# A change to a kernel

A Trainium2 kernel in Tile. Each change is traced through the code before it is run; then its result is given, and at the end why.

## The inputs

From the reference program:

~~~python
D_MODEL = 1024
BATCH = 1
SEQ = 512
DEPTH = 2
CHUNK = 64
Q_BLOCK = 128
RMS_EPS = 1e-6
ROPE_THETA = 500000.0
MLA_ROPE_THETA = 10000.0
MACARON_WEIGHT = 0.5
N_MOD = 9
D_FF = 2816
FOX_HEADS = 8
FOX_HD = 64
FOX_GATE_BIAS = 3.0
DSA_HEADS = 8
DSA_HD = 64
DSA_ROT = DSA_HD // 4
IDX_HEADS = 4
IDX_HD = 64
IDX_ROT = IDX_HD // 4
DSA_TOPK_MAX = 256
MLA_HEADS = 8
MLA_NOPE = 128
MLA_ROPE = 64
MLA_V = 128
MLA_Q_LORA = 384
MLA_KV_LORA = 256
MLA_DOWN = MLA_Q_LORA + MLA_KV_LORA + MLA_ROPE
HYB_SIZES = (FOX_HEADS * FOX_HD, FOX_HEADS * FOX_HD, FOX_HEADS * FOX_HD, FOX_HEADS,
             DSA_HEADS * DSA_HD, DSA_HEADS * DSA_HD, DSA_HEADS * DSA_HD,
             IDX_HEADS * IDX_HD, IDX_HEADS, IDX_HD)
HYB_IN = sum(HYB_SIZES)
HYB_OUT = FOX_HEADS * FOX_HD + DSA_HEADS * DSA_HD
N_EVEN = (DEPTH + 1) // 2
N_ODD = DEPTH // 2
DEPTH_2 = 1
ATTN_GROUPS = ((128, 1), (512, 4), (2048, 16))
N_ATTN_GROUPS = len(ATTN_GROUPS)
HEADS_PER_GROUP = 6
HEAD_DIM = 64
SSD_CONV = 4
def setup_inputs(seed=0):
    out = dict(first_inputs(seed))
    for name, value in second_inputs(seed + 1).items():
        if name != "x":
            out[name + "_2"] = value
    return out
def setup_inputs(seed=0):
    import zlib
    import numpy as np
    out = dict(_drawn_inputs(seed))
    spreads = {}
    factors = {'norm_g': 5.323,
     'fox_b_f': 3.7,
     'mla_q_norm': 8.0,
     'mla_kv_norm': 8.0,
     'rel_bias_2': 8.0,
     'ln1_g_2': 3.216,
     'b_gate_2': 8.0,
     'ssd_conv_b_2': 4.394,
     'ssd_norm_w_2': 6.08,
     'ln2_g_2': 4.465,
     'ffn_conv_b_2': 4.56,
     'final_g_2': 25.507,
     'ssd_d_2': 37.02}
    for name, (base, spread) in spreads.items():
        noise = np.random.default_rng([zlib.crc32(name.encode()), seed]).standard_normal(out[name].shape)
        drawn = base * np.exp(spread * noise) if base else spread * noise
        out[name] = __import__('jax').numpy.asarray(drawn.astype(out[name].dtype))
    for name, factor in factors.items():
        out[name] = (out[name] * factor).astype(out[name].dtype)
    return out
~~~

## The kernel

This version passes the check below. Parts that the changes do not touch are left out, as marked.

~~~python
import math
from contextlib import ExitStack
import numpy as np
import concourse.bass as bass
import concourse.tile as tile
from concourse import mybir
F32 = mybir.dt.float32
F32R = mybir.dt.float32r
BF16 = mybir.dt.bfloat16
I32 = mybir.dt.int32
AF = mybir.ActivationFunctionType
OP = mybir.AluOpType
AX = mybir.AxisListType
PSUM = bass.MemoryType.PSUM
P = 128
T = 512
D = 1024
KD = D // P
# ... lines 19 to 22 left out
NEG = -1e30
TILE_NS = 5200.0
def _n_outer(nk0, nk1, nn0, nn1):
    return [(k, n) for n in range(nn0, nn1) for k in range(nk0, nk1)]
def _k_outer(nk, n0, n1):
# ... lines 28 to 33 stand in the diff
        self.nt = -(-len(blocks) // 8)
        self.base = 0
    def pack(self, inputs):
        m = np.asarray(self.matrix(inputs))
        k, n = m.shape
        b = m.reshape(k // P, P, n // P, P)
        out = np.zeros((self.nt * 8, P, P), np.float32)
        out[:len(self.blocks)] = b[[x[0] for x in self.blocks], :, [x[1] for x in self.blocks], :]
        return np.ascontiguousarray(out.reshape(self.nt, 8, P, P).transpose(0, 2, 1, 3)).reshape(self.nt, P, 8 * P)
HY_IQ, HY_FQ, HY_FK, HY_FV, HY_DQ, HY_DK, HY_DV = 1, 3, 7, 11, 15, 19, 23
def hyb_matrix(i):
    w = i["hyb_w_in"][0]
    o = np.cumsum([0, 512, 512, 512, 8, 512, 512, 512, 256, 4, 64])
# ... lines 47 to 55 stand in the diff
    kr = w[:, 640:][:, MLA_ROT]
    return np.concatenate([w[:, :640], kr, kr], 1)
def mla_up_matrix(i):
    uq = i["mla_w_uq"][0].reshape(384, 8, 192)
    ukv = i["mla_w_ukv"][0].reshape(256, 8, 256)
# ... lines 61 to 70 left out
MLA_G = 18
def _mla_blocks():
    out = []
    for g in range(4):
        out += [(3 + k, 12 + 4 * g + 2 + n) for k in range(2) for n in range(2)]
        out += _n_outer(0, 3, 3 * g, 3 * g + 3)
        out += _n_outer(3, 5, 12 + 4 * g, 12 + 4 * g + 2)
# ... lines 78 to 87 left out
def linears():
    out = []
    def ffn(tag, gate_up, down, first=2):
        gu = _first(KD, [x for f in range(first) for x in (f, NF + f)])
        for f in range(first, NF):
            gu += [(k, f) for k in range(KD)] + [(k, NF + f) for k in range(KD)]
        half = HF * 2 * KD
        out.append(Linear(tag + "u0", gate_up, gu[:half]))
        out.append(Linear(tag + "d0", down, _n_outer(0, HF, 0, KD)))
        out.append(Linear(tag + "u1", gate_up, gu[half:]))
        out.append(Linear(tag + "d1", down, _n_outer(HF, NF, 0, KD)))
    def f1(l, j):
        ffn(f"f{l}{j}", lambda i: np.concatenate([i["ffn_w_gate"][l, j], i["ffn_w_up"][l, j]], 1),
# ... lines 101 to 107 stand in the diff
    out.append(Linear("mg", mla_up_matrix, _mla_blocks()))
    out.append(Linear("mo", lambda i: i["mla_w_out"][0], _n_outer(0, KD, 0, KD)))
    f1(1, 1)
    o = np.cumsum([0, 1152, 1152, 1152, 1024, 1024, 1536, 16, 3072])
    def cols(a, b):
# ... lines 113 to 119 left out
    gate_out = [x for c in range(KD) for x in _n_outer(0, KD, c, c + 1) + _n_outer(0, KD, KD + c, KD + c + 1)]
    out.append(Linear("po", cols(o[3], o[4]), _first(KD, range(4)) + _n_outer(0, KD, 4, KD)))
    out.append(Linear("xb", xbc, _n_outer(0, KD, 0, 13)))
    out.append(Linear("pw", lambda i: i["pool_w_2"][0].reshape(D, 256),
                      [(2 * g + k, n) for g in range(4) for n in range(2) for k in range(2)]))
    out.append(Linear("gb", gated(1, "w_b_2"), gate_out))
    out.append(Linear("zz", cols(o[4], o[5]), _n_outer(0, KD, 0, KD)))
    out.append(Linear("gc", gated(2, "w_c_2"), _ahead(gate_out)))
    out.append(Linear("av", lambda i: np.concatenate([i["w_in_2"][0][:, o[2]:o[2] + 384], np.zeros((D, P), np.float32)], 1),
                      _k_outer(KD, 0, 4)))
    for g in range(3):
        def at(i, g=g):
            w = i["w_in_2"][0]
            c = [w[:, o[j] + 64 * (6 * n + 2 * g):o[j] + 64 * (6 * n + 2 * g) + P] for j in (0, 1) for n in range(3)]
            c += [w[:, o[2] + 64 * (6 * n + 2 * g):o[2] + 64 * (6 * n + 2 * g) + P] for n in (1, 2)]
            return np.concatenate(c, 1)
        out.append(Linear(f"at{g}", at, _k_outer(KD, 6, 8) + _n_outer(0, KD, 0, 6)))
    wa = lambda i: np.concatenate([i["w_a_2"][0], np.zeros((D - 384, D), np.float32)], 0)
    out.append(Linear("ga", lambda i: np.concatenate([cols(o[7], o[7] + D)(i), wa(i)], 1),
                      [x for what, c in GA_ORDER
                       for x in (_n_outer(0, KD, c, c + 1) if what == "g" else _n_outer(0, 3, KD + c, KD + c + 1))]))
    out.append(Linear("wo", lambda i: i["w_o_2"][0], _n_outer(0, KD, 0, KD)))
    ffn("c", lambda i: i["ffn_w_up_2"][0], lambda i: i["ffn_w_down_2"][0])
    return out
def _rows(x, at, n=P):
    out = np.zeros(n, np.float32)
    out[at:at + len(x)] = x
# ... lines 147 to 175 left out
    for at, n, top, limit, step, every in ((0, RA, 255, 128, 1, 1), (RA, RB, 127, 127, 4, 1), (RA + RB, RB, 127, 127, 4, 4)):
# ... lines 177 to 183 left out
def constants():
# ... lines 185 to 188 left out
    def rope(theta, rot, half):
        f = np.exp(-math.log(theta) * 2.0 * np.arange(rot // 2) / rot).astype(np.float32)
        out = np.zeros((P, 2), np.float32)
        for r in range(P):
            a = r % 64
            if rot == 64:
                a = MLA_ROT[a]
            if a < rot:
                out[r] = f[a % (rot // 2)], -1.0 if a < rot // 2 else 1.0
        return out
# ... lines 199 to 213 left out
class Norm:
    def __init__(self, k, h, a, sh, inner, pool=None):
        self.k, self.h, self.a, self.sh, self.inner = k, h, a, sh, inner
        self.ssq = [k.big.tile([P, T], F32, name="ssq")]
        if inner:
            self.ssq.append(pool.tile([P, T], F32, name="ssq1"))
        self.rows = self.ssq
        self.X = None
        self.state = {}
    def add(self, c, sl):
        nc = self.k.nc
        for i, ssq in enumerate(self.ssq):
            kw = {"scale": self.inner(c)} if i else {}
# ... lines 227 to 240 left out
        self.R = k.t()
# ... lines 242 to 260 left out
    def u(self, sl, upto):
# ... lines 262 to 265 left out
        def first(c):
# ... lines 267 to 314 left out
class K:
# ... lines 316 to 318 left out
        self.tc, self.nc, self.dr, self.ctx = tc, tc.nc, dr, ctx
        self.lin = {}
# ... lines 321 to 328 left out
    def pool(self, name, bufs=1, space=None, ctx=None):
        kw = {} if space is None else {"space": space}
        return (ctx or self.ctx).enter_context(self.tc.tile_pool(name=name, bufs=bufs, **kw))
    def setup(self):
        nc = self.nc
        self.cst = self.pool("cst")
        self.wp = self.pool("wp", bufs=self.NRAW)
# ... lines 336 to 338 left out
        self.tiny = self.pool("tiny", bufs=8)
        self.ps = self.pool("ps", bufs=3, space=PSUM)
        self.qs = self.pool("qs", bufs=5, space=PSUM)
        self.ctx.enter_context(self.tc.manual_schedule())
        self.vcol, n = {}, 0
        for name, (c, _) in vectors().items():
# ... lines 345 to 348 left out
        self.ones = self.cst.tile([P, 32], F32, name="ones")
# ... lines 350 to 354 left out
        self.ident = self.const("ident")
# ... lines 356 to 360 left out
        self.chunk = self.const("chunk", BF16)
    def const(self, name, dt=F32, pool=None):
        a, n = self.ccol[name]
        t = (pool or self.cst).tile([P, n], dt, name="c_" + name + str(dt)[-2:])
        self.nc.gpsimd.dma_start(t, self.dr["cst"][:, a:a + n])
        return t
    def v(self, name, c, n=1):
        o = self.vcol[name] + c
        return self.vec[:, o:o + n]
    def vc(self, name, off=0):
        return lambda c: self.v(name, off + c)
    def t(self, shape=(P, T), dt=F32):
        return self.tmp.tile(list(shape), dt, name="t")
    def s(self, n=1):
        return self.tiny.tile([P, n], F32, name=f"s{n}")
    def pm(self):
        return self.ps.tile([P, T], F32, name="pm")
    def pq(self):
        return self.qs.tile([P, T], F32, name="pq")
# ... lines 380 to 382 left out
        t = self.wp.tile([P, 8 * P], F32, name="wraw")
# ... lines 384 to 409 left out
    def use(self, lin, b):
        self.advance(lin.base + b // 8)
    def blk(self, lin, b, n=1):
        g = lin.base + b // 8
        while self.split <= g:
            self._split()
        hi, lo = self.spl[g]
        s = slice((b % 8) * P, (b % 8 + n) * P)
        return hi[:, s], lo[:, s]
    def mm3(self, out, w, x, first, last):
        mm = self.nc.tensor.matmul
        mm(out, w[0], x[0], start=first, stop=False)
        mm(out, w[0], x[1], start=False, stop=False)
        mm(out, w[1], x[0], start=False, stop=last)
    def chain(self, lin, b0, xs, out):
        n = len(xs)
        for i, x in enumerate(xs):
            self.use(lin, b0 + i)
            self.mm3(out, self.blk(lin, b0 + i), x, i == 0, i == n - 1)
            if i % 4 == 3 and i < n - 1:
                yield TILE_NS / 2
        yield TILE_NS / 8 * (n - (n - 1) // 4 * 4)
    def tokens(self, lin, b0, X, ks, outs, n):
        mm = self.nc.tensor.matmul
        for i, k in enumerate(ks):
            b = b0 + i * (4 if n == 3 else n)
            self.use(lin, b)
            w = self.blk(lin, b, n)
            first, last = i == 0, i == len(ks) - 1
            for j, (out, t) in enumerate(outs):
                x = (X[0][:, k, t], X[1][:, k, t])
                mm(out, x[0], w[0], start=first and (n > 2 or j % 2 == 0), stop=False)
                mm(out, x[1], w[0], start=False, stop=False)
                mm(out, x[0], w[1], start=False, stop=last and (n > 2 or j % 2 == 1))
            yield len(outs) * n * TILE_NS / 32
# ... lines 445 to 454 left out
    def side(self, gen, rate=1.0):
        s = [gen, rate, 0.0]
        self.sides.append(s)
        return s
    def join(self, s):
        for _ in s[0]:
            pass
        if s in self.sides:
            self.sides.remove(s)
    def hi_lo(self, hi, lo, src):
        nc = self.nc
        nc.scalar.activation(hi, src, AF.Copy)
        nc.vector.tensor_tensor(lo, src, hi.bitcast(F32), op=OP.subtract)
# ... lines 468 to 485 left out
        R = self.t()
# ... lines 487 to 490 left out
    def colsum(self, p, at, x, sl):
        w = (sl.stop - sl.start) // 4
        for q in range(4):
            self.nc.tensor.matmul(p[32 * q:32 * q + 32, at:at + w], self.ones, x[:, sl.start + q * w:sl.start + q * w + w],
                                  start=True, stop=True, tile_position=(0, 32 * q))
# ... lines 496 to 501 left out
    def spread(self, R, r, m):
        self.nc.vector.tensor_tensor(R[:, :32 * m].rearrange("p (a b) -> p a b", b=32),
                                     self.i32[:, :32 * m].rearrange("p (a b) -> p a b", b=32),
                                     r[:, :, None].to_broadcast([P, m, 32]), op=OP.mult)
    def along(self, pb, at, R, r0, w):
        for q in range(4):
            self.nc.tensor.matmul(pb[:, at + q * w:at + q * w + w], self.selq[:, q * P:q * P + P], R[:, r0:r0 + w],
# ... lines 509 to 522 left out
    def scaled(self, n, src, r, a, sh, dst):
        nc = self.nc
        us = {}
        def first(c):
            if c < n and c not in us:
                us[c] = q = self.t()
                nc.vector.tensor_tensor(q, src(c), r, op=OP.mult)
                if sh is None:
                    nc.scalar.activation(q, q, AF.Copy, scale=a(c))
                else:
                    nc.scalar.activation(q, q, AF.Identity, scale=a(c), bias=sh(c))
        for c in range(n):
            first(c)
            first(c + 1)
            hi, lo = dst(c)
            nc.scalar.activation(hi, us[c], AF.Copy)
            first(c + 2)
# ... lines 540 to 551 stand in the diff
        def tick(ns_):
            for x in todo:
                x[0] -= ns_
            while todo and todo[0][0] <= 0:
                todo.pop(0)[1]()
        def flush():
            while todo:
                todo.pop(0)[1]()
        def half(sl, c):
            po = self.pm()
            for i in range(nk):
                self.use(lin, (c if sl is HALF[1] else n0) * nk + (i if sl is HALF[1] else 0))
                self.mm3(po[:, sl], self.blk(lin, c * nk + i), (xs[i][0][:, sl], xs[i][1][:, sl]), i == 0, i == nk - 1)
                if c == n0 and i == 4:
                    while self.split < min(len(self.order), self.low + self.NSPL):
                        self._split()
                tick(327)
            resid(c, po, sl)
            nm.add(c, sl)
        A, B = HALF
        for c in range(n0, KD):
            half(A, c)
        todo += [[3000, lambda: nm.stats(0)], [6600, lambda: nm.row(0)],
                 [6600, (lambda: nm.more(0)) if head is None else (lambda: nm.u(A, 1))]]
        for c in range(n0, KD):
            half(B, c)
        flush()
        if head is None:
            nm.stats(1)
            nm.row(1)
            nm.more(1)
            return
        hl, b0 = head
        X = nm.X
        out = [self.pq(), self.pq(), self.pq(), self.pm()]
        todo += [[3600, lambda: nm.stats(1)], [7000, lambda: nm.row(1)], [7000, lambda: nm.u(B, 1)]]
        for j, sl in enumerate(HALF):
            for k in range(KD):
                nm.u(sl, k + 1)
                if j == 0 and k >= 6:
                    flush()
                    nm.u(B, k - 4)
                for i in range(4):
                    self.use(hl, b0 + (4 * k + i if j else 0))
                    self.mm3(out[i][:, sl], self.blk(hl, b0 + 4 * k + i), (X[0][:, k, sl], X[1][:, k, sl]),
# ... lines 597 to 601 left out
    def swiglu(self, tag, X, h, gate, nm, head):
        nc = self.nc
        with ExitStack() as st:
            hp = self.pool("hid" + tag, ctx=st)
            def resid(c, po, sl):
                nc.vector.scalar_tensor_tensor(h[:, c, sl], po[:, sl], gate(c), h[:, c, sl], op0=OP.mult, op1=OP.add)
            for half in range(2):
                H = (hp.tile([P, HF, T], F32R, name="hhi"), hp.tile([P, HF, T], F32R, name="hlo"))
                lin = self.lin[f"{tag}u{half}"]
                xs = self.xk(X, range(KD))
# ... lines 612 to 627 left out
                if half == 0:
                    for c in range(KD):
                        po = self.pm()
# ... lines 631 to 682 left out
    def begin(self):
# ... lines 684 to 687 left out
        nm = Norm(self, h, self.modg(0, 0), self.mod(0, 0), None)
# ... lines 689 to 708 left out
        lin = self.lin["f00u0"]
        X = nm.X = self.new_x()
        for c in range(KD):
# ... lines 712 to 722 left out
            for i in range(8):
                self.use(lin, 8 * c + i)
                self.mm3(out[i], self.blk(lin, 8 * c + i), (nm.X[0][:, c, :], nm.X[1][:, c, :]), c == 0, c == KD - 1)
        self.quad = out
        self.X = nm.X
        return h
    def rope_tables(self, j):
# ... lines 730 to 735 left out
        yield TILE_NS
        nc.vector.tensor_scalar(ang, ang, self.rope_c[:, 2 * j:2 * j + 1], None, op0=OP.mult)
        yield TILE_NS
# ... lines 739 to 744 left out
        for dst, quarter in ((self.rs, 0.0), (self.rc, 0.25)):
# ... lines 746 to 748 left out
            yield TILE_NS
# ... lines 750 to 752 left out
            yield TILE_NS
# ... lines 754 to 757 left out
            nc.scalar.activation(dst, r, AF.Sin)
            yield TILE_NS
        nc.vector.tensor_scalar(self.rs, self.rs, self.rope_c[:, 2 * j + 1:2 * j + 2], None, op0=OP.mult)
        yield TILE_NS
    ROT8 = [(x + 8) % 16 if x < 16 else x for x in range(32)]
    ROT16 = [(x + 16) % 32 for x in range(32)]
    def rope(self, dst, src, mask, n=P):
        nc = self.nc
        sw = self.t()
        nc.vector.stream_shuffle(sw[:n], src, mask=mask)
        a = self.t()
# ... lines 769 to 785 stand in the diff
            nc.vector.scalar_tensor_tensor(d[R], d[R], 1.0 / c, q[R], op0=OP.add, op1=OP.mult)
# ... lines 787 to 797 stand in the diff
                    L[i, e] = self.pq()
                    logits(u, e, L[i, e], nk)
                for e in range(2):
                    PP[i, e] = self.pp.tile([P, T], F32, name="pp")
                    soft(u, e, L.pop((i, e)), PP[i, e], nk)
            if 0 <= i - 1 < n:
                u, nk = units[i - 1]
                for e in range(2):
                    pt = self.pq()
                    p = PP.pop((i - 1, e))
                    for j in range(nk):
                        nc.tensor.transpose(pt[:, j * P:j * P + P], p[:, j * P:j * P + P], self.ident)
                    PT[i - 1, e] = self.pt.tile([P, T], F32, name="pt")
                    nc.scalar.activation(PT[i - 1, e][:, :nk * P], pt[:, :nk * P], AF.Copy)
            if 0 <= i - 2 < n:
                u, nk = units[i - 2]
                po = self.pq()
                pts = [PT.pop((i - 2, e)) for e in range(2)]
                for j in range(nk):
                    for e in range(2):
                        o = po[64 * e:64 * e + 64, :P] if width == 64 else po[:, e * P:e * P + P]
                        kw = {"tile_position": (0, 64 * e)} if width == 64 else {}
                        if width == 64:
                            nc.tensor.matmul(o, value(u, e, j), pts[e][:, j * P:j * P + P],
                                             start=j == 0, stop=j == nk - 1, **kw)
                if width != 64:
                    for e in range(2):
                        for j in range(nk):
                            nc.tensor.matmul(po[:, e * P:e * P + P], value(u, e, j), pts[e][:, j * P:j * P + P],
                                             start=j == 0, stop=j == nk - 1)
                done(u, po)
            yield ns
    def soft_rows(self, p, src, mx, scale, n):
        nc = self.nc
        b, l = self.s(), self.s()
# ... lines 833 to 839 stand in the diff
        with st:
# ... lines 841 to 910 stand in the diff
        for b in range(1, 4):
            n = (b + 1) * P
            sc = mp.tile([P, n], F32, name=f"selb{b}")
# ... lines 914 to 920 stand in the diff
                if hh == 0:
                    nc.vector.tensor_scalar(sc, r[:, :n], w, None, op0=OP.mult)
                else:
                    nc.vector.scalar_tensor_tensor(sc, r[:, :n], w, sc, op0=OP.mult, op1=OP.add)
                yield 2 * TILE_NS / 4
            nc.vector.memset(sc[0:64, n - 64:n], NEG)
            for k in range(16):
                nc.vector.max(m8, sc)
                nc.vector.match_replace(out=sc, in_to_replace=m8, in_values=sc, imm_value=-3e38)
                if k % 2:
# ... lines 931 to 965 stand in the diff
            nc.vector.reduce_max(mx, p[:, :nk * P], axis=AX.X)
# ... lines 967 to 982 stand in the diff
            nc.vector.tensor_tensor_reduce(pp[:, :n], p[:, :n], selb[u[1]][:, :n], op0=OP.add, op1=OP.max,
                                           scale=1.0, scalar=-3e38, accum_out=mx)
# ... lines 985 to 996 stand in the diff
            mp = self.pool("mix", ctx=st)
            gp = self.pool("grp", bufs=2, ctx=st)
            self.pp = self.pool("pp", bufs=3, ctx=st)
            self.pt = self.pool("pt", bufs=3, ctx=st)
            lin = self.lin["md"]
            xs = self.xk(X, range(KD))
            raw = mp.tile([P, KD, T], F32, name="o")
            kr = mp.tile([P, T], F32, name="kr")
            p, self.quad = self.quad, None
            ssq = None
            for c in range(6):
                if c >= 4:
                    p.append(self.pm())
                    yield from self.chain(lin, 8 * c, xs, p[c])
                if c == 5:
                    self.rope(kr, p[c], self.ROT16)
                    break
                nc.scalar.activation(raw[:, c, :], p[c], AF.Copy)
# ... lines 1015 to 1019 left out
            X = self.new_x()
# ... lines 1021 to 1023 left out
            o = mp.tile([P, KD, T], F32, name="o")
            G = {}
            done_units = [0]
            def project():
                lin = self.lin["mg"]
                for g in range(4):
                    while g >= 2 and done_units[0] < 4 * (g - 1):
                        yield TILE_NS
                    b0 = MLA_G * g
# ... lines 1033 to 1036 left out
                    p = [self.pm(), self.pm()]
                    yield from self.tokens(lin, b0, X, (3, 4), [
                        (p[t // 2][:, t % 2 * 256:t % 2 * 256 + 256], slice(t * P, t * P + P)) for t in range(4)], 2)
                    for c in range(2):
                        nc.scalar.activation(vt[:, 2 * c:2 * c + 2, :].rearrange("p a b -> p (a b)"), p[c], AF.Copy)
# ... lines 1042 to 1055 left out
            def logits(u, e, p, nk):
# ... lines 1057 to 1066 left out
            def soft(u, e, p, pp, nk):
                mx = self.s()
                nc.vector.reduce_max(mx, p[:, :nk * P], axis=AX.X)
                self.soft_rows(pp, p[:, :nk * P], mx, 192 ** -0.5, nk * P)
            XO = []
            def done(u, po):
                g, b = u
                done_units[0] += 1
                nc.vector.tensor_copy(o[:, 2 * g:2 * g + 2, b * P:b * P + P],
                                      po[:, :2 * P].rearrange("p (a b) -> p a b", b=P))
                if done_units[0] == 14:
                    self.advance(self.lin["mo"].base)
                    XO.extend(self.new_x())
                    for c in range(6):
                        self.hi_lo(XO[0][:, c, :], XO[1][:, c, :], o[:, c, :])
                if done_units[0] == 16:
                    for c in range(6, 8):
                        self.hi_lo(XO[0][:, c, :], XO[1][:, c, :], o[:, c, :])
            units = [((g, b), b + 1) for g in range(4) for b in range(4)]
# ... lines 1086 to 1091 left out
    def second(self, X, h, nm, head):
        nc = self.nc
        self.dram = self.pool("dram", space=bass.MemoryType.DRAM)
        keep = self.dram.tile([P, KD, T], F32, name="keep")
# ... lines 1096 to 1099 left out
        rows = self.toeplitz_rows()
        xs = self.xk(X, range(KD))
        def gate(j, c, p):
# ... lines 1103 to 1105 left out
        def merge(c, g, p, first=False):
# ... lines 1107 to 1111 left out
        with ExitStack() as st:
            sp = self.pool("ssd", ctx=st)
# ... lines 1114 to 1141 left out
            for c in range(KD):
# ... lines 1143 to 1145 left out
                p0 = self.pm()
# ... lines 1147 to 1152 left out
            for c in range(13):
                p0 = self.pm()
# ... lines 1155 to 1169 left out
            for c in range(KD):
                g = c // 2
                p0 = self.pm()
# ... lines 1173 to 1184 left out
            for c in range(KD):
                p0, p1 = self.pm(), self.pm()
# ... lines 1187 to 1197 left out
            for c in range(KD):
                p0 = self.pm()
# ... lines 1200 to 1213 left out
            gs = []
            for c in range(KD + 1):
                if c < KD:
                    p0 = self.pm()
# ... lines 1218 to 1223 left out
        with ExitStack() as st:
            ap = self.pool("att", ctx=st)
            gp = self.pool("att2", bufs=2, ctx=st)
            pp = self.pool("attp", bufs=8, ctx=st)
# ... lines 1228 to 1236 left out
            for g in range(3):
# ... lines 1238 to 1247 left out
                for c in range(6):
                    p0 = self.pm()
# ... lines 1250 to 1257 left out
            gs = []
            ng = 0
            for what, c in GA_ORDER:
                p0 = self.pm()
                if what == "g":
                    yield from self.chain(self.lin["ga"], ng, xs, p0)
                    ng += KD
                    gs.append(gap.tile([P, T], F32, name="ga"))
# ... lines 1266 to 1272 left out
        X = self.new_x()
# ... lines 1274 to 1279 left out
        PHASE[0] = 'wo'
        lin = self.lin["wo"]
        def resid(c, po, sl):
            nc.vector.tensor_tensor(h[:, c, sl], h[:, c, sl], po[:, sl], op=OP.add)
        self.h = h
        yield from self.bridge((lin, KD, self.xk(X, range(KD)), resid, 4), nm(), head)
    def ssd(self, sp, sp2, xb, dtx):
        nc = self.nc
        R = slice(0, 16)
# ... lines 1289 to 1297 left out
        one = self.t()
# ... lines 1299 to 1308 left out
        rows = self.dram.tile([16, T], F32, name="acs")
        nc.gpsimd.dma_start(rows, acs[R])
        yield TILE_NS
        tri = self.const("tri", F32, sp)
# ... lines 1313 to 1320 left out
        for c in range(4):
            s = slice(c * P, c * P + P)
            for g in range(2):
# ... lines 1324 to 1345 left out
                O = sp.tile([P, 8, P], F32, name="O")
# ... lines 1347 to 1359 left out
                for i in range(4):
                    for e in range(2):
                        k = 2 * i + e
                        o = py[64 * e:64 * e + 64, i * P:i * P + P]
                        nc.tensor.matmul(o, xd[:, 64 * k:64 * k + 64], E[:, k, :], start=True, stop=c == 0,
                                         tile_position=(0, 64 * e))
# ... lines 1366 to 1387 left out
        rows = self.dram.tile([6, n], F32, name="relrow")
# ... lines 1389 to 1419 left out
        R = [slice(0, 64), slice(64, 128)]
        M = gp.tile([P, 2, 4, 2], F32, name="M")
        L = gp.tile([P, 2, 4, 2], F32, name="L")
        pp = {}
# ... lines 1424 to 1468 left out
        nc.vector.tensor_tensor(other, other, f2(L), op=OP.mult)
# ... lines 1470 to 1472 left out
        po = [self.qs.tile([P, T], F32, name="pq") for _ in range(2)]
# ... lines 1474 to 1537 left out
                def resid(c, po, sl):
                    nc.vector.tensor_tensor(h[:, c, sl], h[:, c, sl], po[:, sl], op=OP.add)
# ... lines 1540 to 1546 left out
PHASE = ['start']
# ... lines 1548 to 1552 left out
        b1 = ctx.enter_context(ExitStack())
# ... lines 1554 to 1573 left out
        PHASE[0] = "hy_in"
        n2 = Lazy(norm(0, 2))
        k.drive(k.hybrid(n1.X, h, k.mod(0, 5), n2, (lin["f01u0"], 0)))
        k.X = n2.X
# ... lines 1578 to 1584 left out
        PHASE[0] = "mla_dn"
        n5 = Lazy(norm(1, 2))
        k.drive(k.mla(n4.X, h, k.mod(1, 5), n5, (lin["f11u0"], 0)))
        k.X = n5.X
# ... lines 1589 to 1595 left out
        PHASE[0] = "second"
        n7 = Lazy(lambda: Norm(k, k.h, k.vc("ln2"), None, None))
        k.drive(k.second(n6.X, h, n7, (lin["cu0"], 0)))
        PHASE[0] = "cffn"
# ... lines 1600 to 1624 left out
~~~

## The check

Each version is built for the chip and then run in the instruction-level simulator with its race detector on. The run must end, and the outputs must be finite and agree with the reference within bounds. A version can fail by a data race, a semaphore race, a deadlock, NaN or inf, wrong values, a read of memory that it has not written, or a refusal by the build. The simulator fills memory that was never written with NaN and refuses most reads of bytes that still belong to an earlier tile. Tile gives a tile its slot at its first write; tiles of one tag take their slots in the order in which the code first writes them, while other ready work may be reordered; a deadlock over slots is found when the kernel is built. The race detector takes semaphore waits and drains, with what follows from them, as order. Queue order serves between TensorE's matmuls and transposes, except in the row-tile case below; on another engine it does not order a compute instruction's write after an earlier compute instruction's read, whatever the distance. It also counts as data races, when nothing orders them, two engines on one PSUM bank and 32-partition quadrant, reads included; two matmuls from different row tiles of one tiling mode into one bank and quadrant; and two Pool instructions in which different Q7 cores both read or both write the same 16 partitions, the cores being counted from each operand's start partition. A wait on an engine's compute instruction covers its earlier compute instructions. Most reads of SBUF or PSUM bytes last written under another tensor's name are refused, padding included.

## Change 1, to the kernel above

~~~diff
--- before.py
+++ after.py
@@ -28,6 +28,7 @@
     return [(k, n) for k in range(nk) for n in range(n0, n1)]
 def _first(nk, cols):
     return [(k, n) for k in range(nk) for n in cols]
+LEAD = _k_outer(KD, 0, 4) + _n_outer(0, KD, 4, KD)
 class Linear:
     def __init__(self, name, matrix, blocks):
         self.name, self.matrix, self.blocks = name, matrix, blocks
@@ -47,9 +48,20 @@
     fq, fk, fv, ff, dq, dk, dv, iq, iw, ik = [w[:, a:b] for a, b in zip(o[:-1], o[1:])]
     z = np.zeros((D, 28), np.float32)
     return np.concatenate([ik, ff, z[:, :24], iw, z, iq, fq, fk, fv, dq, dk, dv], 1)
+HY_ORDER = ([tuple(range(4)), tuple(range(HY_FV, HY_FV + 4)), HY_FK, HY_FQ + 1, HY_FK + 1, tuple(range(HY_DV, HY_DV + 4)),
+             HY_FQ + 2, HY_FK + 2, HY_FQ + 3, HY_FK + 3] + [n + c for c in range(4) for n in (HY_DQ, HY_DK)])
 def _hyb_blocks():
-    return (_first(KD, range(4)) + _n_outer(0, KD, 4, HY_FV) + _k_outer(KD, HY_FV, HY_DQ)
-            + _n_outer(0, KD, HY_DQ, HY_DV) + _k_outer(KD, HY_DV, HY_DV + 4))
+    out = []
+    for n in HY_ORDER:
+        out += _first(KD, n if isinstance(n, tuple) else (n,))
+    return out
+def _hyb_at(n):
+    b = 0
+    for x in HY_ORDER:
+        first, m = (x[0], len(x)) if isinstance(x, tuple) else (x, 1)
+        if first == n:
+            return b
+        b += KD * m
 MLA_ROT = np.concatenate([np.arange(16), np.arange(32, 48), np.arange(16, 32), np.arange(48, 64)])
 def mla_down_matrix(i):
     w = i["mla_w_down"][0]
@@ -101,7 +113,7 @@
             lambda i: i["ffn_w_down"][l, j], 4 if l == j == 0 else 2)
     f1(0, 0)
     out.append(Linear("hy", hyb_matrix, _hyb_blocks()))
-    out.append(Linear("hyo", lambda i: i["hyb_w_out"][0], _n_outer(0, KD, 0, KD)))
+    out.append(Linear("hyo", lambda i: i["hyb_w_out"][0], LEAD))
     f1(0, 1)
     f1(1, 0)
     out.append(Linear("md", mla_down_matrix, _first(KD, range(4)) + _n_outer(0, KD, 4, 6)))
@@ -540,12 +552,23 @@
             nc.vector.tensor_tensor(lo, us[c], hi.bitcast(F32), op=OP.subtract)
     def norm(self, h, a, sh, inner=None):
         return Norm(self, h, a, sh, inner)
-    def bridge(self, tail, nm, head):
+    def bridge(self, tail, nm, head, lead=None):
         lin, nk, xs, resid, ns = tail
         n0 = KD - ns
+        if lead:
+            out = [self.pm(), self.pm(), self.pm(), self.pq()]
+            for k in range(nk):
+                lead(k)
+                for i in range(n0):
+                    self.use(lin, k * n0 + i)
+                    self.mm3(out[i], self.blk(lin, k * n0 + i), xs[k], k == 0, k == nk - 1)
+                yield n0 * TILE_NS / 8
         for c in range(n0):
-            po = self.pm()
-            yield from self.chain(lin, c * nk, xs, po)
+            if lead:
+                po = out[c]
+            else:
+                po = self.pm()
+                yield from self.chain(lin, c * nk, xs, po)
             resid(c, po, ALL)
             nm.add(c, ALL)
         todo = []
@@ -769,17 +792,18 @@
         nc.vector.tensor_tensor(a[:n], src, self.rc[:n], op=OP.mult)
         nc.vector.tensor_tensor(sw[:n], sw[:n], self.rs[:n], op=OP.mult)
         nc.vector.tensor_tensor(dst, a[:n], sw[:n], op=OP.add)
-    def softplus(self, out, x, rows):
+    def softplus(self, out, x, rows, t=None):
         nc = self.nc
         R = rows
-        e = self.t()
+        t = t or self.t
+        e = t()
         nc.vector.scalar_tensor_tensor(e[R], x, -1.0, x, op0=OP.mult, op1=OP.max)
         nc.scalar.activation(e[R], e[R], AF.Exp, scale=-1.0)
-        d = self.t()
+        d = t()
         nc.vector.tensor_scalar(d[R], e[R], 2.0, None, op0=OP.add)
         nc.vector.reciprocal(d[R], d[R])
         nc.vector.tensor_tensor(e[R], e[R], d[R], op=OP.mult)
-        q = self.t()
+        q = t()
         nc.vector.tensor_tensor(q[R], e[R], e[R], op=OP.mult)
         nc.vector.tensor_scalar(d[R], q[R], 1.0 / 15, None, op0=OP.mult)
         for c in (13, 11, 9, 7, 5, 3):
@@ -787,11 +811,13 @@
         nc.vector.scalar_tensor_tensor(d[R], d[R], 1.0, e[R], op0=OP.add, op1=OP.mult)
         nc.vector.tensor_scalar(d[R], d[R], 2.0, None, op0=OP.mult)
         nc.vector.scalar_tensor_tensor(out, x, 0.0, d[R], op0=OP.max, op1=OP.add)
-    def attend(self, units, logits, soft, value, width, done, ns):
+    def attend(self, units, logits, soft, value, width, done, ns, ready=lambda u: True):
         nc = self.nc
         L, PP, PT = {}, {}, {}
         n = len(units)
         for i in range(n + 2):
+            while i < n and not ready(units[i][0]):
+                yield ns
             if i < n:
                 u, nk = units[i]
                 for e in range(2):
@@ -833,7 +859,7 @@
         nc.vector.tensor_scalar(b, mx, -scale, None, op0=OP.mult)
         nc.scalar.activation(p[:, :n], src, AF.Exp, bias=b, scale=scale, accum_out=l)
         nc.vector.reciprocal(l, l)
-        nc.vector.tensor_scalar(p[:, :n], p[:, :n], l, None, op0=OP.mult)
+        nc.scalar.activation(p[:, :n], p[:, :n], AF.Copy, scale=l)
     def hybrid(self, X, h, gate, nm, head):
         nc = self.nc
         st = ExitStack()
@@ -841,70 +867,83 @@
             mp = self.pool("mix", ctx=st)
             self.pp = self.pool("pp", bufs=3, ctx=st)
             self.pt = self.pool("pt", bufs=3, ctx=st)
+            cp = self.pool("chunk", bufs=2, ctx=st)
             lin = self.lin["hy"]
             xs = self.xk(X, range(KD))
-            at = lambda n: 8 * n
-            def four(name):
-                return mp.tile([P, 4, T], F32, name=name)
-            misc = mp.tile([P, T], F32, name="misc")
-            ik = mp.tile([P, T], F32, name="ik")
-            iq = mp.tile([P, 2, T], F32, name="iq")
+            misc, ik = [cp.tile([P, T], F32, name="dk") for _ in range(2)]
+            iq = [cp.tile([P, T], F32, name="dq") for _ in range(2)]
             first, self.quad = self.quad, None
-            nc.scalar.activation(misc[64:128], first[0][64:128], AF.Copy)
+            nc.scalar.activation(misc[64:128], first[0][64:128], AF.Identity, bias=self.v("b_f", 0)[64:128])
             self.rope(ik[0:64], first[0][0:64], self.ROT8, 64)
             nc.scalar.dma_start(ik[64:128], ik[0:64])
-            self.rope(iq[:, 0, :], first[1], self.ROT8)
-            self.rope(iq[:, 1, :], first[2], self.ROT8)
-            fq, fk = four("b0"), four("b1")
-            nc.scalar.activation(fq[:, 0, :], first[3], AF.Copy)
-            selb = {}
-            index = self.side(self.index(mp, misc, iq, ik, selb), 1.0)
-            for dst, c0 in ((fq, HY_FQ), (fk, HY_FK)):
-                for c in range(c0 == HY_FQ, 4):
-                    p0 = self.pm()
-                    yield from self.chain(lin, at(c0 + c), xs, p0)
-                    nc.scalar.activation(dst[:, c, :], p0, AF.Copy)
-            fv = four("b2")
-            def values(dst, c0):
+            self.rope(iq[0], first[1], self.ROT8)
+            self.rope(iq[1], first[2], self.ROT8)
+            selb, Q, K_, V, O = {}, {}, {}, {}, {}
+            done = {x: [0] * 4 for x in "fd"}
+            def keep(x, dst, c, p):
+                t = dst[x, c] = cp.tile([P, T], F32, name=x + ("q" if dst is Q else "k"))
+                if x == "f":
+                    nc.scalar.activation(t, p, AF.Copy)
+                else:
+                    self.rope(t, p, self.ROT8)
+            keep("f", Q, 0, first[3])
+            index = self.side(self.index(mp, misc, iq, ik, selb), 1.5)
+            def one(x, dst, c, n0):
+                p = self.pm()
+                yield from self.chain(lin, _hyb_at(n0 + c), xs, p)
+                while c >= 2 and done[x][c - 2] < 4:
+                    next(side[x][0])
+                keep(x, dst, c, p)
+            def values(x, c0):
+                t = V[x] = mp.tile([P, 4, T], F32, name=x + "v")
                 p = [self.pm(), self.pm(), self.pm(), self.pq()]
-                yield from self.tokens(lin, at(c0), X, range(KD), [(p[t], slice(t * P, t * P + P)) for t in range(4)], 4)
-                for t in range(4):
-                    nc.scalar.activation(dst[:, t, :], p[t], AF.Copy)
-            yield from values(fv, HY_FV)
-            fo = four("b3")
-            fox = self.side(self.fox(mp, misc, fq, fk, fv, fo), 1.0)
-            dq, dk = four("b4"), four("b5")
-            for dst, c0 in ((dq, HY_DQ), (dk, HY_DK)):
-                for c in range(4):
-                    p0 = self.pm()
-                    yield from self.chain(lin, at(c0 + c), xs, p0)
-                    self.rope(dst[:, c, :], p0, self.ROT8)
-            self.join(index)
-            self.join(fox)
-            dv = four("b0")
-            yield from values(dv, HY_DV)
+                yield from self.tokens(lin, _hyb_at(c0), X, range(KD), [(p[j], slice(j * P, j * P + P)) for j in range(4)], 4)
+                for j in range(4):
+                    nc.scalar.activation(t[:, j, :], p[j], AF.Copy)
+            for x in "fd":
+                O[x] = mp.tile([P, 4, T], F32, name=x + "o")
+            side = {}
+            yield from values("f", HY_FV)
+            yield from one("f", K_, 0, HY_FK)
+            side["f"] = self.side(self.fox(mp, misc, Q, K_, V, O["f"], done["f"]), 1.0)
+            yield from one("f", Q, 1, HY_FQ)
+            yield from one("f", K_, 1, HY_FK)
+            yield from values("d", HY_DV)
+            for c in (2, 3):
+                yield from one("f", Q, c, HY_FQ)
+                yield from one("f", K_, c, HY_FK)
+            for c in range(4):
+                if c == 0:
+                    self.join(index)
+                    del misc, ik, iq
+                yield from one("d", Q, c, HY_DQ)
+                yield from one("d", K_, c, HY_DK)
+                if c == 0:
+                    side["d"] = self.side(self.dsa(Q, K_, V, O["d"], selb, done["d"]), 1.0)
+            PHASE[0] = 'hy_out'
+            self.join(side["f"])
             self.advance(self.lin["hyo"].base)
-            do = four("b1")
             X = self.new_x()
-            for c in range(4):
-                self.hi_lo(X[0][:, c, :], X[1][:, c, :], fo[:, c, :])
-            PHASE[0] = 'dsa'
-            yield from self.dsa(dq, dk, dv, do, selb, X)
-            PHASE[0] = 'hy_out'
-            lin = self.lin["hyo"]
+            def lead(k):
+                while k >= 4 and done["d"][k - 4] < 4:
+                    next(side["d"][0])
+                self.hi_lo(X[0][:, k, :], X[1][:, k, :], O["fd"[k // 4]][:, k % 4, :])
             xs = self.xk(X, range(KD))
-            yield from self.bridge((lin, KD, xs, self.resid(h, gate), 4), nm(), head)
+            yield from self.bridge((self.lin["hyo"], KD, xs, self.resid(h, gate), 4), nm(), head, lead)
     def resid(self, h, gate):
         def add(c, po, sl):
             self.nc.vector.scalar_tensor_tensor(h[:, c, sl], po[:, sl], gate(c), h[:, c, sl], op0=OP.mult, op1=OP.add)
         return add
     def index(self, mp, misc, iq, ik, selb):
         nc = self.nc
-        iwt = mp.tile([P, 4, 32], F32, name="iwt")
+        iwt = mp.tile([P, 4, 4], F32, name="iwt")
+        ff = self.fgate = mp.tile([P, 4, 8], F32, name="ff")
         p = self.pq()
         for b in range(4):
-            nc.tensor.transpose(p[:, b * 32:b * 32 + 32], misc[96:128, b * P:b * P + P], self.ident[96:128, 96:128])
-        nc.scalar.activation(iwt.rearrange("p a b -> p (a b)"), p[:, :P], AF.Copy, scale=0.5 * 0.125)
+            nc.tensor.transpose(p[:, b * 64:b * 64 + 64], misc[64:128, b * P:b * P + P], self.ident[64:128, 64:128])
+        pv = p[:, :256].rearrange("p (a b) -> p a b", b=64)
+        nc.scalar.activation(iwt, pv[:, :, 32:36], AF.Copy, scale=0.5 * 0.125)
+        nc.scalar.activation(ff, pv[:, :, :8], AF.Copy, scale=-1.0)
         yield 500
         selb[0] = self.chunk
         m8 = mp.tile([P, 8], F32, name="m8")
@@ -914,7 +953,7 @@
             for hh in range(4):
                 e = slice(64 * (hh % 2), 64 * (hh % 2) + 64)
                 p = self.pq()
-                nc.tensor.matmul(p[:, :n], iq[e, hh // 2, b * P:b * P + P], ik[e, :n], start=True, stop=True)
+                nc.tensor.matmul(p[:, :n], iq[hh // 2][e, b * P:b * P + P], ik[e, :n], start=True, stop=True)
                 r = self.t()
                 nc.scalar.activation(r[:, :n], p[:, :n], AF.Relu)
                 w = iwt[:, b, hh:hh + 1]
@@ -931,35 +970,45 @@
                     yield TILE_NS / 2
             nc.vector.tensor_scalar(sc, sc, -2e38, NEG, op0=OP.is_gt, op1=OP.mult)
             selb[b] = sc
-    def fox(self, mp, misc, q, k, v, o):
-        nc = self.nc
-        R = slice(64, 72)
-        x, g = self.t(), misc
-        nc.vector.tensor_scalar(x[R], misc[R], self.v("b_f", 0)[R], -1.0, op0=OP.add, op1=OP.mult)
-        self.softplus(g[R], x[R], R)
-        yield TILE_NS
-        one = self.t()
-        nc.vector.memset(one[R], 1.0)
-        nc.vector.tensor_tensor_scan(g[R], one[R], g[R], 0.0, op0=OP.mult, op1=OP.add)
-        nc.vector.tensor_scalar(g[R], g[R], 8.0, None, op0=OP.mult)
-        gb = mp.tile([P, T], BF16, name="fgb")
-        nc.vector.memset(gb, 0.0)
-        for i in range(3):
-            r = slice(32 * i, 32 * i + 8)
-            nc.vector.tensor_copy(gb[r], g[R])
-            if i < 2:
-                nc.vector.tensor_tensor(g[R], g[R], gb[r], op=OP.subtract)
-        yield TILE_NS
+    def fox(self, mp, misc, Q, K_, V, o, done_):
+        nc = self.nc
+        tri = self.const("tri", F32, mp)
+        ones = mp.tile([P, P], F32, name="ones128")
+        nc.vector.memset(ones, 1.0)
         oh = mp.tile([P, 8, P], BF16, name="oh")
         ohc = self.const("oh8", F32, mp)
-        nc.vector.tensor_copy(oh, ohc[:, :, None].to_broadcast([P, 8, P]))
+        nc.scalar.activation(oh, ohc[:, :, None].to_broadcast([P, 8, P]), AF.Copy)
+        x = self.fgate.rearrange("p a b -> p (a b)")
+        sp = self.s(32)
+        self.softplus(sp, x, slice(0, P), lambda: self.s(32))
         yield TILE_NS
+        p = self.pq()
+        nc.tensor.matmul(p[:, :32], tri, sp, start=True, stop=False)
+        for b in range(1, 4):
+            nc.tensor.matmul(p[:, 8 * b:32], ones, sp[:, :32 - 8 * b], start=False, stop=b == 3)
+        yield 1700
+        g, gs = self.s(32), mp.tile([P, 4, 96], F32, name="gs")
+        nc.vector.memset(gs, 0.0)
+        nc.vector.tensor_scalar(g, p[:, :32], 8.0, None, op0=OP.mult)
+        for i in range(3):
+            h = self.tiny.tile([P, 32], BF16, name="gh")
+            nc.vector.tensor_copy(h, g)
+            nc.vector.tensor_copy(gs[:, :, 32 * i:32 * i + 8], h.rearrange("p (a b) -> p a b", b=8))
+            if i < 2:
+                nc.vector.tensor_tensor(g, g, h, op=OP.subtract)
+        yield 1700
+        p = self.pq()
+        for b in range(4):
+            nc.tensor.transpose(p[:96, b * P:b * P + P], gs[:, b, :], self.ident)
+        gb = mp.tile([P, T], BF16, name="fgb")
+        nc.scalar.activation(gb[:96], p[:96], AF.Copy)
+        yield 1700
         def logits(u, e, p, nk):
             c, b = u
             r = slice(64 * e, 64 * e + 64)
             n = nk * P
-            nc.tensor.matmul(p[:, :n], q[r, c, b * P:b * P + P], k[r, c, :n], start=True, stop=False)
-            nc.tensor.matmul(p[:, :n], oh[:, 2 * c + e, :], gb[:, :n], start=False, stop=False)
+            nc.tensor.matmul(p[:, :n], Q["f", c][r, b * P:b * P + P], K_["f", c][r, :n], start=True, stop=False)
+            nc.tensor.matmul(p[:, :n], oh[:96, 2 * c + e, :], gb[:96, :n], start=False, stop=False)
             nc.tensor.matmul(p[:, n - P:n], self.identb, self.causal, start=False, stop=True)
         def soft(u, e, p, pp, nk):
             mx = self.s()
@@ -967,16 +1016,17 @@
             self.soft_rows(pp, p[:, :nk * P], mx, 0.125, nk * P)
         def done(u, po):
             c, b = u
-            nc.vector.tensor_copy(o[:, c, b * P:b * P + P], po[:, :P])
+            nc.scalar.activation(o[:, c, b * P:b * P + P], po[:, :P], AF.Copy)
+            done_[c] += 1
         units = [((c, b), b + 1) for c in range(4) for b in range(4)]
-        yield from self.attend(units, logits, soft, lambda u, e, j: v[:, j, u[0] * P + 64 * e:u[0] * P + 64 * e + 64],
-                               64, done, 4000)
-    def dsa(self, q, k, v, o, selb, X):
+        yield from self.attend(units, logits, soft, lambda u, e, j: V["f"][:, j, u[0] * P + 64 * e:u[0] * P + 64 * e + 64],
+                               64, done, 4000, lambda u: ("f", u[0]) in K_)
+    def dsa(self, Q, K_, V, o, selb, done_):
         nc = self.nc
         def logits(u, e, p, nk):
             c, b = u
             r = slice(64 * e, 64 * e + 64)
-            nc.tensor.matmul(p[:, :nk * P], q[r, c, b * P:b * P + P], k[r, c, :nk * P], start=True, stop=True)
+            nc.tensor.matmul(p[:, :nk * P], Q["d", c][r, b * P:b * P + P], K_["d", c][r, :nk * P], start=True, stop=True)
         def soft(u, e, p, pp, nk):
             mx = self.s()
             n = nk * P
@@ -985,12 +1035,11 @@
             self.soft_rows(pp, pp[:, :n], mx, 0.125, n)
         def done(u, po):
             c, b = u
-            nc.vector.tensor_copy(o[:, c, b * P:b * P + P], po[:, :P])
-            if b == 3:
-                self.hi_lo(X[0][:, 4 + c, :], X[1][:, 4 + c, :], o[:, c, :])
+            nc.scalar.activation(o[:, c, b * P:b * P + P], po[:, :P], AF.Copy)
+            done_[c] += 1
         units = [((c, b), b + 1) for c in range(4) for b in range(4)]
-        yield from self.attend(units, logits, soft, lambda u, e, j: v[:, j, u[0] * P + 64 * e:u[0] * P + 64 * e + 64],
-                               64, done, 4000)
+        yield from self.attend(units, logits, soft, lambda u, e, j: V["d"][:, j, u[0] * P + 64 * e:u[0] * P + 64 * e + 64],
+                               64, done, 2700, lambda u: ("d", u[0]) in K_)
     def mla(self, X, h, gate, nm, head):
         nc = self.nc
         with ExitStack() as st:
~~~

### Trace

1. The diff in order.
- `LEAD`, `HY_ORDER`, `_hyb_blocks`, `_hyb_at`: new weight block order for "hy"; "hyo" becomes k-outer for columns 0-3.
- `bridge(..., lead)`: 3 `pm` banks and 1 `pq` bank held over eight k steps.
- `softplus(..., t)`: scratch may come from tag `s32`.
- `attend(..., ready)`: waits at trace time for a K tile.
- `soft_rows`: the last scaling moves to ScalarE.
- `hybrid`: pool "chunk", bufs=2, tags dk, dq, fq, fk; dsa becomes a side generator, as fox already was.
- `index`: 64-row transposes, `iwt`, `fgate`.
- `fox`: cumulative sum by matmul; `gs`, `gb[:96]`, `oh[:96]`.
- `dsa`: chunk dictionaries, counters, ns 2700.

2. Does the weight order agree with its readers? `HY_ORDER` has 4+4+1+1+1+4+4+8 = 27 columns. `_hyb_at(HY_FV)` = 32 and `_hyb_at(HY_DV)` = 32+32+24 = 88, both multiples of 4, so a 4-block slice stays inside an 8-block tile. The calls follow the same order: FV, FK, FQ+1, FK+1, DV, then Q/K of 2 and 3, then DQ/DK pairs. In "hyo", lead uses `k * n0 + i` (0..31) and `half` uses `c * nk + i`, starting at 32 for c=4; `LEAD` places both there. Closed.

3. Is the gate value unchanged? `misc[64:128]` holds ff at 64..71 and iw at 96..99. The transposed 64 columns therefore carry ff at 0..7 and iw at 32..35, as `pv[:, :, :8]` and `pv[:, :, 32:36]` read. The bias is added on the way in, and scale -1.0 gives -(f+b), the old `x`. The three `ones` matmuls add block j-b into block j for b=1..3, completing the prefix given `tri` within a block. The lines filling `tri` are left out. The start matmul covers columns 0..31, so later ones accumulate on set bits, as the Trainium skill's PSUM page describes. `gs` is memset before its partial writes; the transpose gives 96 rows; both `gb` and `oh` are read only in `[:96]`. No unwritten row is read.

4. Are the chunk slots reused safely? Tag fq holds c=0 and 1; c=2 runs after `done[x][c - 2] < 4` turns false. Unit (0,3) is i=3 and finishes at i=5, unit (1,1), whose K tile exists. For c=3 the same needs unit (2,1), and K 2 exists. In dk, `misc` and `ik` were last read by index, which is joined before d c=0. `fox` keeps the argument `misc` but does not access it. Closed.

5. Can `next(side[...])` run out? The last d unit is i=15, finished at i=17, before that iteration's yield. lead(7) stops once the counter is 4. `fgate` is made in index's first step, registered before fox and driven during the FV product. Closed. The new tiles replace six 8 KiB tensors with four, plus 16 KiB of chunks in place of 8 KiB of misc, ik and iq; net growth is negative.

6. Fox and dsa now overlap; do they share tags? `self.pp` and `self.pt` are created once with bufs=3, and `pq` has 5. Previously `self.join(fox)` preceded dsa. Now `side["d"]` starts after K d0, while `self.join(side["f"])` comes after all d chunks. Fox time before dsa starts: 10400 (Q1,K1) + 20800 (V d) + 20800 (Q2..K3) + 10400 (Q d0,K d0) = 62400 ns at rate 1. Its prologue costs 5200+1700×3 = 10300, leaving about 52000/4000 = 13 of 18 iterations. About three fox units with logits remain, so the two attends interleave.

7. Slots for one attend alone: iteration i writes PP[i,0] and PP[i,1] before it transposes PP[i-1,*]. With three slots PP[i,1] waits for the transposes of PP[i-1,0]. Those need only PE, one `pq` bank and the two L banks, so one attend moves. Three slots thus already serve four overlapping tiles, with no spare.

8. Slots for both. Name fox tiles F, dsa tiles D. After fox iteration i, F_i0 and F_i1 are live. The first dsa iteration gives D_00 the third slot; D_01 has none until F_i0 is transposed in fox iteration i+1. There PE writes Lf0, Lf1 and pt0 (`pq` held: Ld01, Lf0, Lf1, pt0), which frees F_i0, so D_01 proceeds. pt1 frees F_i1 and F_(i+1)0 takes that slot. F_(i+1)1 now needs a slot while D_00, D_01 and F_(i+1)0 are all live.

9. Who frees one? D_00 is freed by transposes in dsa iteration 1, which follow `L[i, e] = self.pq()` for both e. Fox's Exp into F_(i+1)1 waits on ScalarE, whose queue the skill gives as strict FIFO. Behind it in code order stand the copies out of pt0 and pt1 and the copy `nc.scalar.activation(o[...], po...)`, which this change moved to ScalarE. `pq` then holds Lf1, pt0, pt1 and po: four. L_d10 takes the fifth, and L_d11 needs a sixth. PE cannot reach the transposes of D_00 without it, and ScalarE cannot free a bank without D_00's slot. The circle is closed. If fox steps again first, its own second L meets the same wall.

10. Does reordering escape? If the builder lets the pt copies pass the blocked Exp, pt0, pt1 and po drain and L_d11 fits. The pt tag is short too, with four tiles carried between iterations in three slots. A 1:1 alternation then peaks at exactly five banks and can move. `self.ctx.enter_context(self.tc.manual_schedule())` suggests code order on each engine, but how far it reorders is not printed. The interleaving itself depends on `drive`, left out.

11. Remaining places. The lead phase holds one `pq` and leaves four, with fox already joined, which suffices for dsa alone. `pm` is not used by the sides, so three lead banks are free of contention. `ready` cannot stall the final join, because every f K tile exists by then. ScalarE scale with the `[P,1]` operand `l` is legal.

12. Weighing: arithmetic, indices, space and chunk reuse close. The open fault is the shared pp, pt and `pq` slots once fox and dsa interleave. In per-engine code order this is a slot cycle found at the build; only reordering by the builder would let it through. The forecast is a deadlock, with a considerable chance of passing.

Verdict before the run: it deadlocks (chance of passing: 47 in 100).

### Result

The version deadlocked.

~~~text
DeadlockException: Deadlock detected!
Tile wraw_4840 (needed by I-4841, InstDMACopy from kernel.py::396) is waiting for a slot of tag 'wraw' (without tag= or offset=, a tile's tag is its name) of pool 'wp' (bufs=3); all of that tag's slots are held by wraw_4498, wraw_4580, wraw_4710.
Tile pq_4800 (needed by I-4801, InstMatmult from kernel.py::1029) is waiting for a slot of tag 'pq' (without tag= or offset=, a tile's tag is its name) of pool 'qs' (bufs=5); all of that tag's slots are held by pq_4762, pq_4784, pq_4789, pq_4794, pq_4798.
Tile pp_4775 (needed by I-4781, InstActivation from kernel.py::860) is waiting for a slot of tag 'pp' (without tag= or offset=, a tile's tag is its name) of pool 'pp' (bufs=3); all of that tag's slots are held by pp_4728, pp_4737, pp_4766.
If the tiles on a line above must be live at the same time, raise bufs= for their tag or give some of them another tag.
  line 1670, in kernel: with tile.TileContext(nc) as tc:
~~~

## Trying a fix

Steps 8 and 9 found it. dsa likely holds pp_4728 and pp_4737, fox pp_4766; fox's Exp I-4781 needs pp_4775. Banks pq_4762, 4784, 4789, 4794 wait behind it, pq_4798 is dsa's, so I-4801 lacks pq_4800. Two attends carry four pp and four pt tiles.

~~~diff
--- before.py
+++ after.py
@@ -866,6 +866,6 @@
         with st:
             mp = self.pool("mix", ctx=st)
-            self.pp = self.pool("pp", bufs=3, ctx=st)
-            self.pt = self.pool("pt", bufs=3, ctx=st)
+            self.pp = self.pool("pp", bufs=4, ctx=st)
+            self.pt = self.pool("pt", bufs=4, ctx=st)
             cp = self.pool("chunk", bufs=2, ctx=st)
             lin = self.lin["hy"]
~~~

With four slots each, a new pp tile waits at most for transposes in its own iteration. These need both logits banks and a transpose bank, at most four of five. A new pt tile waits at most for the value products in its own iteration, which need two transpose banks and po. The lead phase leaves four banks to dsa alone. The pools grow by 4 KiB per partition, about what the change saved. The unknown SBUF total and later faults remain the risk. Chance of passing: 77 in 100.

The patched version passed the check.

The run confirms that four `pp` and four `pt` slots let both attends move in unchanged code order; it was not run on a chip. It does not show whether both raises are needed, since no run tested either alone. The patch cures the fault for the check, adds no order and gives up 4 KiB per partition. "about what the change saved" guesses at left-out widths, such as that of `tri`. No other printed place needs mending.

## Why change 1 failed

The rule is Tile's slot accounting at the build with each engine's order kept: a write that waits for a slot holds back everything later in its queue, so what frees the slot must not depend on work queued behind that write. In the passing kernel `self.join(fox)` came before dsa, so only one attend at a time carried `pp` and `pt` tiles into its next iteration. The wraw wait is likely a consequence.

On a chip. The build stops while the instructions are being ordered, so no program exists and nothing reaches a chip.

The trace in hindsight. Step 9 decided it, with the slots counted in step 8, and both hold. Step 6's "at rate 1" timing and step 8's exact interleaving rested on the left-out `drive`.

Step 10's doubt whether the `pt` copies may pass the Exp is settled by the message: they did not. Its "peaks at exactly five banks" was not run. The short `pt` tag it named is raised to 4 in the patched version, but no run shows whether that tag alone would have stopped the build. The wraw waiter was not foreseen. The 47 in 100 came from not knowing how far the builder reorders.

To carry over. When two generators that ran one after the other are interleaved over shared tile pools, add up the tiles both carry across a yield. Then check that what frees a slot does not depend, directly or through a slot of another tag, on work queued behind the write that waits for it.
